# A change to a kernel

A Trainium2 kernel in Tile for eight cores. Each change is traced through the code before it is run; then its result is given, and at the end why.

## The inputs

From the reference program:

~~~python
D_MODEL = 1024
BATCH = 1
SEQ = 512
DEPTH = 2
CHUNK = 64
N_EVEN = (DEPTH + 1) // 2
N_ODD = DEPTH // 2
D_MIX = D_MODEL
D_A = D_MIX // 2
A_HEADS = 8
A_HEAD_DIM = D_A // A_HEADS
A_CONV = 4
LRU_C = 8.0
D_B = D_MIX // 2
B_GROUPS = 8
B_GROUP_DIM = D_B // B_GROUPS
SGU_BLOCK = 128
N_HEADS = 16
HEAD_DIM = D_MODEL // N_HEADS
N_PREV_CHUNKS = 8
BAND = (N_PREV_CHUNKS + 1) * CHUNK
MAX_REL = 256
N_REL = 2 * MAX_REL + 1
D_FF = 2752
FFN_CONV = 3
EPS = 1e-6
NEG_INF = -1e30
kernel_name = "hybrid_rglru_sgu_bandattn_convffn"
~~~

The reference program's inputs, by name, type and shape, before any split over the cores:

~~~text
x: bfloat16 [1, 512, 1024]
norm_ab: bfloat16 [1, 1024]
w_in_ab: bfloat16 [1, 1024, 2048]
lru_conv_w: bfloat16 [1, 4, 512]
lru_conv_b: bfloat16 [1, 512]
lru_gate_r_w: bfloat16 [1, 8, 64, 64]
lru_gate_r_b: bfloat16 [1, 512]
lru_gate_i_w: bfloat16 [1, 8, 64, 64]
lru_gate_i_b: bfloat16 [1, 512]
lru_lambda: bfloat16 [1, 512]
sgu_ln_g: bfloat16 [1, 512]
sgu_ln_b: bfloat16 [1, 512]
sgu_w: bfloat16 [1, 8, 128, 128]
sgu_b: bfloat16 [1, 8, 128]
w_out_ab: bfloat16 [1, 1024, 1024]
norm_attn: bfloat16 [1, 1024]
w_qkv: bfloat16 [1, 1024, 3072]
rel_bias: bfloat16 [1, 16, 513]
w_o: bfloat16 [1, 1024, 1024]
norm_ffn: bfloat16 [2, 1024]
ffn_w_up: bfloat16 [2, 1024, 5504]
ffn_conv_w: bfloat16 [2, 3, 5504]
ffn_conv_b: bfloat16 [2, 5504]
ffn_w_down: bfloat16 [2, 2752, 1024]
norm_final: bfloat16 [1024]
~~~

## The kernel

This version passes the check below. Parts that the changes do not touch are left out, as marked.

~~~python
from concourse import mybir
import concourse.bass as bass
from concourse.masks import make_identity
ALL8 = ("core_a", "core_b", "hbm")
GROUPS = [list(range(8))]
PIECES = [(0, 256), (256, 512)]
T = 512
KT = 8
FF = 344
FFT = [128, 128, 88]
PAD = 4
LRU_C = 8.0
EPS = 1e-6
BF = mybir.dt.bfloat16
F16 = mybir.dt.float16
F32 = mybir.dt.float32
F32R = mybir.dt.float32r
I32 = mybir.dt.int32
AF = mybir.ActivationFunctionType
ALU = mybir.AluOpType
AX = mybir.AxisListType
def input_shard_spec():
# ... lines 23 to 42 left out
class K:
    def __init__(self, tc, ins, outs):
        self.tc = tc
        self.nc = tc.nc
        self.ins = {k: v[:] for k, v in ins.items()}
        self.out = outs[0]
    def rstd(self, out, ms):
        self.nc.gpsimd.tensor_tensor(out, ms, self.powc[:, 0:1].broadcast_to(list(ms.shape)), ALU.pow)
    def row_diag(self, j, rstd):
        nt = (PIECES[j][1] - PIECES[j][0]) // 128
        dg = self.work.tile([128, nt, 128], F32R, tag="dg", name="dg")
        for t in range(nt):
            self.nc.vector.tensor_scalar(dg[:, t, :], self.ident[:], rstd[:, t : t + 1], None, ALU.mult)
        return dg
    def row_bcast(self, rb, j, dg, tag="misc", bufs=2):
        nc = self.nc
        s, e = PIECES[j]
        n = e - s
        psb = self.ps.tile([128, n], F32, tag=tag, bufs=bufs, name="psb")
        for t in range(n // 128):
            nc.tensor.matmul(
                psb[:, t * 128 : (t + 1) * 128], lhsT=self.ones_r[:], rhs=dg[:, t, :], start=True, stop=True
            )
        nc.scalar.copy(rb[:, PAD + s : PAD + e], psb[:])
    def load(self):
        nc, ins = self.nc, self.ins
        W = self.wpool
        dma = nc.sync.dma_start
        x = ins["x"][0]
        self.xin = W.tile([128, 4, 1024], BF, name="xin")
        self.w_in = W.tile([128, KT, 256], BF, name="w_in")
        self.w_in16 = W.tile([128, KT, 256], F16, name="w_in16")
        self.w_out = W.tile([128, KT, 128], BF, name="w_out")
        self.w_o = W.tile([128, KT, 128], BF, name="w_o")
        self.w_qkv = W.tile([128, KT, 3, 128], BF, name="w_qkv")
        self.w_up = [W.tile([128, KT, 2, FF], BF, name=f"w_up{l}") for l in range(2)]
        self.w_dn = [W.tile([128, 3, KT, 128], BF, name=f"w_dn{l}") for l in range(2)]
        self.xs = W.tile([128, 4, 128], BF, name="xs")
        self.prA = W.tile([8, 128], BF, name="prA")
        self.prN = W.tile([8, 128], BF, name="prN")
        self.prB = W.tile([4, 128], BF, name="prB")
        self.prC = W.tile([16, FF], BF, name="prC")
        self.gates = W.tile([65, 2, 64], BF, name="gates")
        self.sguw = W.tile([128, 128], BF, name="sguw")
        self.bsrow = W.tile([1, 128], BF, name="bsrow")
        self.lnb_b = W.tile([128, 64], BF, name="lnb_b")
        self.relraw = W.tile([2, 513], BF, name="relraw")
        self.reltab = W.tile([2, 640], BF, name="reltab")
        self.relr = W.tile([128, 2, 512], BF, name="relr")
        self.relw = W.tile([128, 2, 512], BF, name="relw")
        prA, prB = self.prA, self.prB
        adma = nc.scalar.dma_start
        nc.vector.memset(prA[:], 0.0)
        g = nc.gpsimd.dma_start
        g(out=prA[0:4, 0:64], in_=ins["lru_conv_w"][0])
        g(out=prA[4:5, 0:64], in_=ins["lru_conv_b"])
# ... lines 99 to 119 left out
        wo = ins["w_out_ab"][0]
        dma(out=self.w_out[0:64, :, :], in_=wo[0:512, :].rearrange("(r p) c -> p r c", p=64))
        dma(out=self.w_out[64:128, :, :], in_=wo[512:1024, :].rearrange("(r p) c -> p r c", p=64))
        self.load_up(0, 0)
        dma(out=prB[0:1, :], in_=ins["norm_attn"])
# ... lines 125 to 131 left out
    def load2(self):
        ins = self.ins
        g = self.nc.gpsimd.dma_start
        g(out=self.gates[64:65, 1, :], in_=ins["lru_gate_i_b"])
        g(out=self.sguw[:], in_=ins["sgu_w"][0, 0])
        g(out=self.bsrow[:], in_=ins["sgu_b"][0])
        g(out=self.lnb_b[:], in_=ins["sgu_ln_b"].broadcast_to([128, 64]))
    def load_rel(self):
        nc = self.nc
        nc.gpsimd.tensor_copy(self.reltab[:, 255:639], self.relraw[:, 512:128:-1])
        nc.gpsimd.tensor_copy(self.reltab[:, 0:255], self.relraw[:, 512:513].broadcast_to([2, 255]))
        scr = nc.dram_tensor("rel_scratch", [2, 640], BF)
        nc.sync.dma_start(out=scr[:, 0:639], in_=self.reltab[:, 0:639])
        for h in range(2):
            nc.sync.dma_start(out=self.relr[:, h, :], in_=bass.AP(scr, h * 640, [[1, 128], [1, 512]]))
        self.flip = self.wpool.tile([128, 128], BF, name="flip")
        nc.gpsimd.memset(self.flip[:], 0.0)
        nc.gpsimd.affine_select(
            out=self.flip[:], in_=self.flip[:], compare_op=ALU.not_equal, fill=1.0, base=-127,
            pattern=[[1, 128]], channel_multiplier=1,
        )
    def gated(self, after, **kw):
        d = self.nc.sync.dma_start(**kw)
        if after is not None:
            self.tc.add_manual_dep(
                d.ins, after.ins.name,
                mybir.DependencyInfo(mybir.DependencyClass.Sync, mybir.DependencyReason.DATA),
                reason="keep bulk loads behind the exchange",
            )
        return d
    def load_up(self, l, g, after=None):
        self.gated(
            after,
            out=self.w_up[l][:, :, g, :],
            in_=self.ins["ffn_w_up"][l, :, bass.ds(self.pid * FF + 2752 * g, FF)].rearrange(
                "(t p) c -> p t c", p=128
            ),
        )
    def load_dn(self, l, after=None):
        wd = self.ins["ffn_w_down"][l].rearrange("(r q) c -> q r c", q=FF)
        for t in range(3):
            self.gated(
                after, out=self.w_dn[l][0 : FFT[t], t, :, :], in_=wd[t * 128 : t * 128 + FFT[t], :, :]
            )
    def load_wo(self, after=None):
        ins = self.ins
        self.gated(after, out=self.w_o[:], in_=ins["w_o"][0].rearrange("(r p) c -> p r c", p=128))
    def load_dn0(self, after):
        self.load_dn(0, after)
    def load_attn(self, after=None):
        nc, ins = self.nc, self.ins
        for s in range(3):
            self.gated(
                after,
                out=self.w_qkv[:, :, s, :],
                in_=ins["w_qkv"][0, :, bass.ds(self.pid * 128 + 1024 * s, 128)].rearrange(
                    "(t p) c -> p t c", p=128
                ),
            )
    def prep(self):
        nc = self.nc
        W = self.wpool
        self.ident = W.tile([128, 128], BF, name="ident")
        make_identity(nc, self.ident[:])
        self.zw = W.tile([128, 256], BF, name="zw")
        nc.vector.memset(self.zw[:], 0.0)
    def warm(self, count):
        if count:
            ps = self.ps.tile([128, 256], F32, tag="acc", bufs=2, name="pswarm")
            for _ in range(2 * count):
                self.nc.tensor.matmul(ps[:], lhsT=self.zw[:, 0:128], rhs=self.zw[:], start=True, stop=True)
    def prep_more(self):
        nc = self.nc
        W = self.wpool
        self.ident16 = W.tile([128, 128], F16, name="ident16")
        nc.vector.tensor_copy(self.ident16[:], self.ident[:])
        self.powc = W.tile([128, 1], F32, name="powc")
        nc.vector.memset(self.powc[:, 0:1], -0.5)
        self.tiny = W.tile([64, 1], F32, name="tiny")
        nc.vector.memset(self.tiny[:], 1e-30)
        self.ones = W.tile([1, 64], BF, name="ones")
        nc.vector.memset(self.ones[:], 1.0)
        self.mean1 = W.tile([128, 1], BF, name="mean1")
        nc.vector.memset(self.mean1[:], 1.0 / 1024)
        self.ones_r = W.tile([128, 128], F32R, name="ones_r")
        nc.vector.memset(self.ones_r[:].bitcast(F32), 1.0)
        self.xT = W.tile([128, KT, PAD + T], BF, name="xT")
        nc.vector.memset(self.xT[:, :, 0:PAD], 0.0)
        self.rb = [W.tile([128, PAD + T], F32, name=f"rb{i}") for i in range(2)]
        for b in self.rb:
            nc.vector.memset(b[:, 0:PAD], 0.0)
        self.ac = W.tile([65, T], F16, name="ac")
        nc.vector.memset(self.ac[64:65, :], 1.0)
        for st in range(2):
            nc.vector.memset(self.x_recv[st][0][:, :, 0:1], 0.0)
    def prep2(self):
        nc = self.nc
        W = self.wpool
        pst = self.ps.tile([128, 8], BF, tag="misc", bufs=2, name="pstn")
        nc.tensor.transpose(pst[:], self.prN[:], self.ident[0:8, 0:8])
        self.pn = W.tile([128, 8], F32, name="pn")
        nc.vector.tensor_copy(self.pn[:], pst[:])
    def fold(self, c0, c1):
        self.nc.vector.tensor_tensor(
            self.w_in16[:, :, c0:c1], self.w_in[:, :, c0:c1],
            self.pn[:].unsqueeze(2).broadcast_to([128, KT, c1 - c0]), ALU.mult,
        )
    def prep3(self):
        nc = self.nc
        W = self.wpool
        pst = self.ps.tile([128, 8], BF, tag="acc", bufs=2, name="pst")
        nc.tensor.transpose(pst[:], self.prA[:], self.ident[0:8, 0:8])
        self.pa = W.tile([128, 8], F32, name="pa")
        nc.vector.tensor_copy(self.pa[:], pst[:])
    def prep3_sp(self):
        nc, pa = self.nc, self.pa
        W = self.wpool
        sp = W.tile([64, 8], F32, name="sp")
        lam = pa[0:64, 5:6]
        nc.vector.tensor_scalar(sp[:, 0:1], lam, -1.0, None, ALU.mult)
        nc.vector.tensor_tensor(sp[:, 3:4], lam, sp[:, 0:1], ALU.min)
        nc.vector.tensor_scalar(sp[:, 4:5], sp[:, 0:1], 0.0, None, ALU.max)
        nc.scalar.activation(sp[:, 1:2], sp[:, 3:4], AF.Exp)
        nc.scalar.activation(sp[:, 2:3], sp[:, 1:2], AF.Ln, bias=1.0)
        nc.scalar.preload_act_table_set("gelu_apprx_tanh_and_others")
        self.sp = sp
    def prep3_tail(self):
        nc, sp = self.nc, self.sp
        nc.vector.tensor_tensor(sp[:, 6:7], sp[:, 4:5], sp[:, 2:3], ALU.add)
        nc.vector.tensor_scalar(sp[:, 5:6], sp[:, 6:7], 0.25 * LRU_C, None, ALU.mult)
        nc.vector.tensor_scalar(sp[:, 7:8], sp[:, 6:7], -0.5 * LRU_C, None, ALU.mult)
    def prep4(self):
        nc = self.nc
        W = self.wpool
        psw = self.ps.tile([128, 128], BF, tag="misc", bufs=2, name="psw")
        nc.tensor.transpose(psw[:], self.sguw[:], self.ident[:])
        self.swT = W.tile([128, 128], BF, name="swT")
        nc.vector.tensor_copy(self.swT[:], psw[:])
        nc.vector.memset(self.swT[64:128, 0:64], 0.0)
        psc = self.ps.tile([128, 128], F32, tag="misc", bufs=2, name="psc")
        nc.tensor.matmul(psc[64:128, :], lhsT=self.lnb_b[:], rhs=self.swT[:], start=True, stop=False)
        nc.tensor.matmul(
            psc[64:128, :], lhsT=self.ones[0:1, 0:64], rhs=self.bsrow[:], start=False, stop=True
        )
        self.sguC = W.tile([128, 128], F32, name="sguC")
        nc.vector.tensor_copy(self.sguC[64:128, :], psc[64:128, :])
    def prep_res(self):
        nc = self.nc
        self.xres = self.wpool.tile([128, T], F32, name="xres")
        psx = self.ps.tile([128, T], BF, tag="acc", bufs=2, name="psx")
        for t in range(4):
            nc.tensor.transpose(psx[:, t * 128 : (t + 1) * 128], self.xs[:, t, :], self.ident[:])
        nc.vector.tensor_copy(self.xres[:], psx[:])
        pst = self.ps.tile([128, 52], BF, tag="acc", bufs=2, name="pstb")
        for t in range(3):
            nc.tensor.transpose(
                pst[0 : FFT[t], t * 16 : (t + 1) * 16], self.prC[:, t * 128 : t * 128 + FFT[t]],
                self.ident[0:16, 0:16],
            )
        nc.tensor.transpose(pst[:, 48:52], self.prB[:], self.ident[0:4, 0:4])
        self.pc = self.wpool.tile([128, 52], F32, name="pc")
        nc.vector.tensor_copy(self.pc[:, 0:32], pst[:, 0:32])
        nc.vector.tensor_copy(self.pc[0 : FFT[2], 32:48], pst[0 : FFT[2], 32:48])
        nc.vector.tensor_copy(self.pc[:, 48:52], pst[:, 48:52])
        for r0, r1, c0, c1 in ((0, 128, 1, 32), (0, FFT[2], 33, 48)):
            v = self.pc[r0:r1, c0:c1:2]
            nc.vector.tensor_scalar(v, v, 0.5, None, ALU.mult)
    def prep_bias(self):
        nc = self.nc
        for h in range(2):
            psf = self.ps.tile([128, 512], F32, tag="up", bufs=4, name="psf")
            nc.tensor.matmul(psf[:], lhsT=self.flip[:], rhs=self.relr[:, h, :], start=True, stop=True)
            nc.scalar.activation(self.relw[:, h, :], psf[:], AF.Copy, scale=-1.0)
        nc.gpsimd.memset(self.relw[0:64, :, 448:512], 1e30)
    def first_sq(self, t, eng):
        nc = self.nc
        acc = self.ss0[:, t : t + 1]
        junk = self.work.tile([128, 1024], BF, tag="asb", name="junk")
        if eng == "a":
            nc.scalar.activation(junk[:], self.xin[:, t, :], AF.Square, scale=1.0 / 32, accum_out=acc)
        else:
            nc.vector.tensor_tensor_reduce(
                junk[:], self.xin[:, t, :], self.xin[:, t, :], 1.0 / 1024, 0.0, ALU.mult, ALU.add, acc
            )
    def first_rstd(self, j):
        t0, t1 = PIECES[j][0] // 128, PIECES[j][1] // 128
        ss = self.ss0[:, t0:t1]
        rstd = self.small.tile([128, t1 - t0], F32, tag="fn_r", name="rstd")
        self.nc.vector.tensor_scalar(ss, ss, EPS, None, ALU.add)
        self.rstd(rstd[:], ss)
        return rstd
    def first_T(self, j, tag, bufs):
# ... lines 324 to 329 left out
        for k0 in range(0, KT, kpb):
            pst = self.ps.tile([128, kpb, n], BF, tag=tag, bufs=bufs, name="pstx")
# ... lines 332 to 340 left out
    def mixer_mm(self, j, part):
        nc = self.nc
        s, e = PIECES[j]
        n = e - s
        nt = n // 128
        xT = self.xT
        if part == "v":
            ps = self.ps.tile([128, nt, 64], F32, tag="acc", bufs=2, name="psv")
            for t in range(nt):
                for k in range(KT):
                    nc.tensor.matmul(
                        ps[:, t, :],
                        lhsT=xT[:, k, PAD + s + t * 128 : PAD + s + (t + 1) * 128],
                        rhs=self.w_in16[:, k, 192:256],
                        start=k == 0,
                        stop=k == KT - 1,
                    )
        else:
            c0, c1, halo = (0, 128, 3) if part == "z" else (128, 192, 0)
            ps = self.ps.tile([128, n + halo], F32, tag="up", bufs=4, name="psz")
            for k in range(KT):
                nc.tensor.matmul(
                    ps[0 : c1 - c0, :], lhsT=self.w_in16[:, k, c0:c1], rhs=xT[:, k, PAD + s - halo : PAD + e],
                    start=k == 0, stop=k == KT - 1,
                )
        self.mx[j]["ps" + part] = ps
    def mixer_v(self, j, rstd):
        nc = self.nc
        s, e = PIECES[j]
        n = e - s
        nt = n // 128
        st = self.mx[j]
        W = self.work
        gv = W.tile([128, nt, 64], F32, tag="gv", name="gv")
        for t in range(nt):
            nc.scalar.activation(gv[:, t, :], st["psv"][:, t, :], AF.Gelu_apprx_tanh, scale=rstd[:, t : t + 1])
        st["gv"] = gv
    def mixer_ln(self, j):
        nc = self.nc
        nt = (PIECES[j][1] - PIECES[j][0]) // 128
        gv = self.mx[j]["gv"]
        lnst = self.keep.tile([128, nt, 6], F32, name=f"lnst{j}")
        for t in range(nt):
            nc.vector.bn_stats(lnst[:, t, :], gv[:, t, :])
        self.bcast(self.ln_recv[j][:], lnst[:].rearrange("p t f -> p (t f)"))
    def mixer_z(self, j):
        s, e = PIECES[j]
        z = self.work.tile([128, e - s + 3], F32, tag="mz", name="mz")
        self.nc.vector.tensor_tensor(z[:], self.mx[j]["psz"][:], self.rb[1][:, PAD + s - 3 : PAD + e], ALU.mult)
        self.mx[j]["z"] = z
    def mixer_conv(self, j):
        nc = self.nc
        s, e = PIECES[j]
        n = e - s
        st = self.mx[j]
        W = self.work
        pa, z = self.pa, st["z"]
        c = W.tile([64, n], F32, tag="cva", bufs=1, name="cva")
        nc.vector.tensor_scalar(c[:], z[0:64, 3 : 3 + n], pa[0:64, 3:4], pa[0:64, 4:5], ALU.mult, ALU.add)
        c2 = W.tile([64, n], F32, tag="cvb", bufs=1, name="cvb")
        nc.vector.scalar_tensor_tensor(c2[:], z[0:64, 2 : 2 + n], pa[0:64, 2:3], c[:], ALU.mult, ALU.add)
        c3 = W.tile([64, n], F32, tag="cvc", bufs=1, name="cvc")
        nc.vector.scalar_tensor_tensor(c3[:], z[0:64, 1 : 1 + n], pa[0:64, 1:2], c2[:], ALU.mult, ALU.add)
        self.mixer_ln(j)
        ac = self.ac
        nc.vector.scalar_tensor_tensor(ac[0:64, s:e], z[0:64, 0:n], pa[0:64, 0:1], c3[:], ALU.mult, ALU.add)
    def mixer_psr(self, j):
        s, e = PIECES[j]
        psr = self.ps.tile([64, 2, e - s], F32, tag="misc", bufs=2, name="psr")
        for g in range(2):
            self.nc.tensor.matmul(
                psr[:, g, :], lhsT=self.gates[:, g, :], rhs=self.ac[:, s:e], start=True, stop=True
            )
        self.mx[j]["psr"] = psr
    def mixer_gelu(self, j):
        nc = self.nc
        s, e = PIECES[j]
        n = e - s
        st = self.mx[j]
        W = self.work
        z = st["z"]
        gu = W.tile([128, n], F32, tag="gu", name="gu")
        nc.scalar.activation(gu[64:128, :], z[64:128, 3 : 3 + n], AF.Gelu_apprx_tanh)
        st.update(gu=gu)
    def mixer_gelu_a(self, j):
        nc = self.nc
        s, e = PIECES[j]
        n = e - s
        st = self.mx[j]
        W = self.work
        zg = W.tile([64, n], F32, tag="mzg", name="mzg")
        nc.vector.tensor_tensor(zg[:], st["psg"][0:64, :], self.rb[1][0:64, PAD + s : PAD + e], ALU.mult)
        ga = W.tile([64, n], F32, tag="ga", name="ga")
        nc.scalar.activation(ga[:], zg[:], AF.Gelu_apprx_tanh)
        st.update(ga=ga)
    def mixer_gates_a(self, j):
        nc = self.nc
        s, e = PIECES[j]
        n = e - s
        st = self.mx[j]
        W = self.work
        sp = self.sp
        psr = st["psr"]
        th = W.tile([64, 2, n], F32, tag="th", bufs=1, name="th")
        nc.scalar.activation(th[:], psr[:], AF.Tanh, scale=0.5)
        tt = W.tile([64, n], F32, tag="tt", bufs=1, name="tt")
        nc.scalar.activation(tt[:], th[:, 0, :], AF.Tanh, bias=sp[:, 5:6], scale=sp[:, 5:6])
        st.update(th=th, tt=tt)
    def mixer_gates_b(self, j):
        nc = self.nc
        s, e = PIECES[j]
        n = e - s
        st = self.mx[j]
        W = self.work
        sp = self.sp
        th, tt = st["th"], st["tt"]
        nc.scalar.preload_act_table_set("natural_log_exp_and_others")
        lg = W.tile([64, n], F32, tag="llg", bufs=1, name="llg")
        nc.scalar.activation(lg[:], tt[:], AF.Ln, bias=self.tiny[:], scale=0.25)
        a = W.tile([64, n], F32, tag="la", bufs=1, name="la")
        nc.scalar.activation(a[:], th[:, 0, :], AF.Exp, bias=sp[:, 7:8], scale=sp[:, 7:8])
        sq = W.tile([64, n], F32, tag="lsq", bufs=1, name="lsq")
        nc.scalar.activation(sq[:], lg[:], AF.Exp, scale=0.5)
        st.update(a=a, sq=sq)
    def mixer_ix(self, j):
        nc = self.nc
        s, e = PIECES[j]
        n = e - s
        st = self.mx[j]
        W = self.work
        th = st["th"]
        ix = W.tile([64, n], F32, tag="lix", bufs=1, name="lix")
        nc.vector.scalar_tensor_tensor(ix[:], th[:, 1, :], 1.0, self.ac[0:64, s:e], ALU.add, ALU.mult)
        st["ix"] = ix
    def mixer_scan(self, j):
        nc = self.nc
        s, e = PIECES[j]
        n = e - s
        st = self.mx[j]
        W = self.work
        a, sq, ix = st["a"], st["sq"], st["ix"]
        ia = W.tile([64, n], F32, tag="lia", bufs=1, name="lia")
        nc.vector.scalar_tensor_tensor(ia[:], a[:], 1.0, ix[:], ALU.add, ALU.mult)
        self.mixer_sgu_m(j)
        u = W.tile([64, n], F32, tag="lu", bufs=1, name="lu")
        nc.vector.tensor_tensor(u[:], ia[:], sq[:], ALU.mult)
        h = self.hs
        init = 0.0 if s == 0 else h[:, s - 1 : s]
        nc.vector.tensor_tensor_scan(h[:, s:e], a[:], u[:], init, ALU.mult, ALU.add)
        y = self.ypay[j]
        nc.vector.tensor_tensor(y[0:64, :], h[:, s:e], st["ga"][:], ALU.mult)
        self.bcast(self.y_recv[j][:], y)
    def mixer_sgu(self, j):
        nc = self.nc
        s, e = PIECES[j]
        n = e - s
        nt = n // 128
        W = self.work
        st = self.mx[j]
        mv = self.small.tile([128, nt, 2], F32, tag="mv", name="mv")
        rv = self.ln_recv[j][:].rearrange("p r (t f) -> p r t f", f=6)
        for t in range(nt):
            self.arrived = nc.vector.bn_aggr(mv[:, t, :], rv[:, :, t, :])
        rstd = self.small.tile([128, nt], F32, tag="lnr", name="lnr")
        nc.vector.tensor_scalar(rstd[:], mv[:, :, 1], EPS, None, ALU.add)
        self.rstd(rstd[:], rstd[:])
        st["ln"] = mv, rstd
    def mixer_vn(self, j):
        nc = self.nc
        s, e = PIECES[j]
        nt = (e - s) // 128
        st = self.mx[j]
        mv, rstd = st["ln"]
        vn = self.work.tile([128, nt, 64], F16, tag="vn", name="vn")
        for t in range(nt):
            nc.vector.tensor_scalar(
                vn[:, t, :], st["gv"][:, t, :], mv[:, t, 0:1], rstd[:, t : t + 1], ALU.subtract, ALU.mult
            )
        st["vn"] = vn
    def mixer_sgu_mm(self, j):
        nc = self.nc
        s, e = PIECES[j]
        n = e - s
        nt = n // 128
        W = self.work
        st = self.mx[j]
        vn = st["vn"]
        psm = self.ps.tile([128, n], F32, tag="misc", bufs=2, name="psm")
        for t in range(nt):
            nc.tensor.matmul(
                psm[64:128, t * 128 : (t + 1) * 128], lhsT=vn[:, t, :], rhs=self.swT[:], start=True, stop=True
            )
        st["psm"] = psm
    def mixer_sgu_m(self, j):
# ... lines 535 to 538 left out
        W = self.work
# ... lines 540 to 542 left out
        m = W.tile([128, n], F32, tag="sgm", name="sgm")
# ... lines 544 to 550 left out
        )
        nc.gpsimd.tensor_tensor(y[64:128, :], m[64:128, :], st["gu"][64:128, :], ALU.mult)
    def sem(self):
        self.nsem += 1
        return self.cc.sems[self.nsem - 1]
    def bcast(self, recv, src):
        sem = self.sem()
        self.cc.remote_dma_broadcast_einops(
            recv, src[:], remote_sem=sem, repeat="R p f -> S p R f"
        )
        trig = self.nc.cur_bb.bb.instructions[-1]
        self.cc.wait_inc(sem, 16, acquire=[recv])
        return trig
    def proj_out(self, j, recv, w):
        nc = self.nc
        s, e = PIECES[j]
        ps = self.ps.tile([128, e - s], F32, tag="acc", bufs=2, name="pso")
        for r in range(8):
            nc.tensor.matmul(ps[:], lhsT=w[:, r, :], rhs=recv[:, r, :], start=r == 0, stop=r == 7)
        return ps
    def resid(self, j, ps, stage, gcol):
        nc = self.nc
        s, e = PIECES[j]
        n = e - s
        xr = self.xres[:, s:e]
        nc.vector.tensor_tensor(xr, xr, ps[:], ALU.add)
        g = self.pc[:, gcol : gcol + 1]
        sq = self.work.tile([128, n], BF, tag="sq", name="sq")
        if stage == 0 and j == 0:
            nc.gpsimd.tensor_tensor(sq[:], xr, xr, ALU.mult)
        else:
            nc.scalar.activation(sq[:], xr, AF.Square)
        pay = self.xpay[stage][j]
        if stage < 3:
            nc.vector.tensor_scalar(pay[:, 0 : n // 2].bitcast(BF), xr, g, None, ALU.mult)
            return sq, None
        xg = self.work.tile([128, n], BF, tag="xgf", name="xgf")
        nc.vector.tensor_scalar(xg[:], xr, g, None, ALU.mult)
        return sq, xg
    def send_x(self, j, stage, sqxg):
        nc = self.nc
        sq, xg = sqxg
        s, e = PIECES[j]
        n = e - s
        nt = n // 128
        pay = self.xpay[stage][j]
        pss = self.ps.tile([128, nt], F32, tag="misc", bufs=2, name="pss")
        for t in range(nt):
            nc.tensor.matmul(
                pss[:, t : t + 1], lhsT=sq[:, t * 128 : (t + 1) * 128], rhs=self.mean1[:],
                start=True, stop=True,
            )
        if xg is not None:
            pst = self.ps.tile([128, n], BF, tag="misc", bufs=2, name="pstf")
            for t in range(nt):
                nc.tensor.transpose(
                    pst[:, t * 128 : (t + 1) * 128], xg[:, t * 128 : (t + 1) * 128], self.ident[:]
                )
            nc.scalar.copy(pay[:, 0 : n // 2].bitcast(BF), pst[:])
        nc.vector.tensor_scalar(pay[:, n // 2 : n // 2 + nt], pss[:], EPS / 8, None, ALU.add)
        return self.bcast(self.x_recv[stage][j][:, :, 1:], pay)
    def norm_stats(self, j, stage):
        nc = self.nc
        s, e = PIECES[j]
        n = e - s
        nt = n // 128
        recv = self.x_recv[stage][j]
        ss = self.small.tile([128, nt], F32, tag="nss", name="nss")
        self.arrived = nc.vector.tensor_reduce(
            ss[:], recv[:, :, 1 + n // 2 : 1 + n // 2 + nt].rearrange("p r t -> p t r"), AX.X, ALU.add
        )
        rstd = self.small.tile([128, nt], F32, tag="nrs", name="nrs")
        self.rstd(rstd[:], ss[:])
        return rstd
    def norm_in(self, j, stage):
        recv = self.x_recv[stage][j]
        rstd = self.norm_stats(j, stage)
        if j > 0 and stage != 1:
            m = (PIECES[j - 1][1] - PIECES[j - 1][0]) // 2
            self.nc.vector.tensor_copy(recv[:, :, 0:1], self.x_recv[stage][j - 1][:, :, m : m + 1])
        return rstd
    def ffn_up(self, l, stage, pending, bulk=None):
        nc = self.nc
        rb = self.rb[stage % 2]
        W = self.work
        items = [(j, t, g) for j in range(len(PIECES)) for t in range(3) for g in range(2)]
        st = {}
        trig = {}
        def col(t, g, i):
            m = FFT[t]
            c = t * 16 + ((3 * l + i) * 2 + g if i < 3 else 12 + 2 * l + g)
            return self.pc[0:m, c : c + 1]
        def mm(i):
            j, t, g = items[i]
            n = PIECES[j][1] - PIECES[j][0]
            m = FFT[t]
            ps = self.ps.tile([128, n + 2], F32, tag="up", bufs=4, name="psup")
            for k in range(KT):
                nc.tensor.matmul(
                    ps[0:m, :],
                    lhsT=self.w_up[l][:, k, g, t * 128 : t * 128 + m],
                    rhs=self.x_recv[stage][j][:, k, 0 : 1 + n // 2].bitcast(BF),
                    start=k == 0,
                    stop=k == KT - 1,
                )
            st["ps", i] = ps
        def scale(i):
            j, t, g = items[i]
            s, e = PIECES[j]
            n = e - s
            m = FFT[t]
            ps = st.pop(("ps", i))
            z = W.tile([128, n + 2], F16, tag="fz", bufs=4, name="fz")
            nc.vector.tensor_tensor(z[0:m, :], ps[0:m, :], rb[0:m, PAD + s - 2 : PAD + e], ALU.mult)
            a = W.tile([128, n], F16, tag="fa", name="fa")
            nc.scalar.activation(
                a[0:m, :], z[0:m, 2 : 2 + n], AF.Identity, bias=col(t, g, 3), scale=col(t, g, 2)
            )
            b = W.tile([128, n], F16, tag="fb", bufs=4, name="fb")
            nc.scalar.activation(b[0:m, :], z[0:m, 1 : 1 + n], AF.Copy, scale=col(t, g, 1))
            st["z", i] = (z, a, b, n)
        def tap(i):
            _, t, g = items[i]
            m = FFT[t]
            z, a, b, n = st["z", i]
            c0 = W.tile([128, n], F16, tag="fc0", bufs=3, name="fc0")
            nc.vector.scalar_tensor_tensor(
                c0[0:m, :], z[0:m, 0:n], col(t, g, 0), a[0:m, :], ALU.mult, ALU.add
            )
            st["c0", i] = c0
        def add(i):
            _, t, g = items[i]
            m = FFT[t]
            z, a, b, n = st.pop(("z", i))
            c0 = st.pop(("c0", i))
            c = W.tile([128, n], F16, tag=f"fd{g}", bufs=3, name="fd")
            eng = nc.gpsimd if g == 1 and i < len(items) - 1 else nc.vector
            eng.tensor_tensor(c[0:m, :], c0[0:m, :], b[0:m, :], ALU.add)
            st["c", i] = c
            if g == 0:
                th = W.tile([128, n], F32, tag="fth", name="fth")
                nc.scalar.activation(th[0:m, :], c[0:m, :], AF.Tanh, scale=0.5)
                st["th", i] = th
        def gate(i):
            _, t, g = items[i]
            m = FFT[t]
            th, gt = st.pop(("th", i)), st.pop(("c", i))
            sg = W.tile([128, 256], F16, tag="fsg", name="fsg")
            nc.vector.scalar_tensor_tensor(sg[0:m, :], th[0:m, :], 1.0, gt[0:m, :], ALU.add, ALU.mult)
            st["sg", i] = sg
        def hidden(i):
            j, t, g = items[i]
            m = FFT[t]
            sg, ut = st.pop(("sg", i)), st.pop(("c", i + 1))
            h = self.hpay[l][j][t]
            eng = nc.gpsimd if i < len(items) - 2 else nc.vector
            eng.tensor_tensor(h[:], sg[0:m, :], ut[0:m, :], ALU.mult)
            trig[j, t] = self.bcast(self.h_recv[l][j][t][:], h)
        n = len(items)
        r0 = self.norm_in(0, stage)
        bulk[0](self.arrived)
        r1 = dg = None
        for i in range(n + 2):
            if i < n:
                if i == 6:
                    self.row_bcast(rb, 1, dg)
                if i == 0:
                    pending[0]()
                mm(i)
                if i == 0:
                    self.row_bcast(rb, 0, self.row_diag(0, r0))
                if i == 1:
                    pending[1]()
                scale(i)
                if i == 0:
                    continue
            late = i >= n
            if i - 1 < n:
                tap(i - 1)
            if not late and i % 2 == 1 and i >= 3:
                gate(i - 3)
            if i - 1 < n:
                add(i - 1)
            if not late and i % 2 == 1 and i >= 3:
                hidden(i - 3)
            if late and i == n + 1:
                gate(n - 2)
                hidden(n - 2)
            if i == 2:
                r1 = self.norm_in(1, stage)
                bulk[1](self.arrived)
            if i == 3:
                dg = self.row_diag(1, r1)
        return trig
    def ffn_down(self, j, l, mid=None):
        nc = self.nc
        s, e = PIECES[j]
        n = e - s
        ps = self.ps.tile([128, n], F32, tag="acc", bufs=2, name="psd")
        for t in range(3):
            m = FFT[t]
            recv = self.h_recv[l][j][t]
            for r in range(8):
                nc.tensor.matmul(
                    ps[:], lhsT=self.w_dn[l][0:m, t, r, :], rhs=recv[:, r, :],
                    start=(t == 0 and r == 0), stop=(t == 2 and r == 7),
                )
            if t == 0 and mid is not None:
                mid()
        return ps
    def qk_mm(self, j, stage, mid=None):
        nc = self.nc
        n = PIECES[j][1] - PIECES[j][0]
        xg = self.x_recv[stage][j]
        pq = self.ps.tile([128, 2, n], F32, tag="acc", bufs=2, name="psqk")
        for i in range(2):
            for k in range(KT):
                nc.tensor.matmul(
                    pq[:, i, :], lhsT=self.w_qkv[:, k, i, :], rhs=xg[:, k, 1 : 1 + n // 2].bitcast(BF),
                    start=k == 0, stop=k == KT - 1,
                )
            if i == 0 and mid is not None:
                mid()
        return pq
    def qk_scale(self, j, stage, pq):
        nc = self.nc
        s, e = PIECES[j]
        rb = self.rb[stage % 2][:, PAD + s : PAD + e]
        nc.vector.scalar_tensor_tensor(self.qT[:, s:e], pq[:, 0, :], -0.125, rb, ALU.mult, ALU.mult)
        nc.vector.tensor_tensor(self.kT[:, s:e], pq[:, 1, :], rb, ALU.mult)
    def v_mm(self, j, stage, rstd):
# ... lines 782 to 784 left out
        for t in range(s // 128, e // 128):
            ps = self.ps.tile([128, 128], F32, tag="up", bufs=4, name="psv2")
# ... lines 787 to 793 left out
    def attn_scores(self, qt):
        nc = self.nc
        W = self.work
        w = (qt + 1) * 128
        mx = self.small.tile([128, 6], F32, tag="amx", bufs=4, name="amx")
        p = W.tile([128, 2, w], F16, tag=f"ap{qt}", bufs=1, name="ap")
        for h in range(2):
            hp = slice(h * 64, (h + 1) * 64)
            pss = self.ps.tile([128, w], F32, tag="up", bufs=4, name="pssc")
# ... lines 803 to 806 left out
            sb = W.tile([128, 512], F32, tag="asb", name="asb")
# ... lines 808 to 816 left out
    def attn_norm(self, pm):
        p, mx = pm
        self.nc.vector.reciprocal(mx[:, 4:6], mx[:, 2:4])
        for h in range(2):
            self.nc.vector.tensor_scalar(p[:, h, :], p[:, h, :], mx[:, 4 + h : 5 + h], None, ALU.mult)
    def attn_T(self, qt, pm, mid=None):
        nc = self.nc
        if mid is not None:
            mid()
        p, _ = pm
        w = (qt + 1) * 128
        out = []
        for h in range(2):
            pst = self.ps.tile([128, w], F16, tag="misc", bufs=2, name="pstp")
            for b in range(qt + 1):
                nc.tensor.transpose(
                    pst[:, b * 128 : (b + 1) * 128], p[:, h, b * 128 : (b + 1) * 128], self.ident16[:]
                )
            pt = self.work.tile([128, 512], F16, tag="apt", bufs=4, name="apt")
            if h == 0:
                nc.scalar.copy(pt[:, 0:w], pst[:])
            else:
                nc.vector.tensor_copy(pt[:, 0:w], pst[:])
            out.append(pt)
        return out
    def attn_pv(self, qt, pts):
        nc = self.nc
        pso = self.ps.tile([128, 128], F32, tag="acc", bufs=2, name="psov")
        for h in range(2):
            hp = slice(h * 64, (h + 1) * 64)
            for b in range(qt + 1):
                nc.tensor.matmul(
                    pso[hp, :], lhsT=self.vt[:, b, hp], rhs=pts[h][:, b * 128 : (b + 1) * 128],
                    start=b == 0, stop=b == qt,
                )
        j = next(j for j, (s, e) in enumerate(PIECES) if s <= qt * 128 < e)
        s, e = PIECES[j]
        nc.vector.tensor_copy(self.opay[j][:, qt * 128 - s : (qt + 1) * 128 - s], pso[:])
        if (qt + 1) * 128 == e:
            self.bcast(self.o_recv[j][:], self.opay[j])
    def final(self, j):
# ... lines 858 to 863 left out
        for t in range(nt):
            fo = self.work.tile([128, 8, 128], BF, tag="asb", name="fo")
# ... lines 866 to 871 left out
    def build(self):
        tc, nc = self.tc, self.nc
        NP = len(PIECES)
# ... lines 875 to 882 left out
        ):
            kp = self.keep
            ln = [e - s for s, e in PIECES]
            self.ln_recv = [kp.tile([128, 8, ln[j] // 128 * 6], F32, name=f"lnr{j}") for j in range(NP)]
            self.ypay = [kp.tile([128, ln[j]], F16, name=f"yp{j}") for j in range(NP)]
            self.y_recv = [kp.tile([128, 8, ln[j]], F16, name=f"yr{j}") for j in range(NP)]
            xw = [n // 2 + n // 128 for n in ln]
            self.xpay = [[kp.tile([128, xw[j]], F32, name=f"xp{st}_{j}") for j in range(NP)] for st in range(4)]
            xr = [[kp.tile([128, 8, 1 + xw[j]], F32, name=f"xr{st}_{j}") for j in range(NP)] for st in range(2)]
            self.x_recv = [xr[0], xr[1], xr[0], xr[1]]
            self.hpay = [[[kp.tile([FFT[t], ln[j]], F16, name=f"hp{l}_{j}_{t}") for t in range(3)] for j in range(NP)] for l in range(2)]
            hr = [[kp.tile([FFT[t], 8, ln[j]], F16, name=f"hr{j}_{t}") for t in range(3)] for j in range(NP)]
            self.h_recv = [hr, hr]
            self.opay = [kp.tile([128, ln[j]], F16, name=f"op{j}") for j in range(NP)]
            self.o_recv = self.y_recv
            self.qT = kp.tile([128, T], F16, name="qT")
            self.kT = kp.tile([128, T], F16, name="kT")
            self.vt = kp.tile([128, 4, 128], F16, name="vt")
            self.hs = kp.tile([64, T], F32, name="hs")
            shared = [*self.ln_recv, *self.y_recv]
            shared = [t[:] for t in shared]
            for st in range(2):
                shared += [t[:, :, 1:] for t in self.x_recv[st]]
            for j in range(NP):
                shared += [t[:] for t in hr[j]]
            nsem = (1 + 1 + 4 + 6 + 1) * NP
            with tc.collective(replica_groups=GROUPS, shared_outs=shared, sems=nsem) as self.cc:
                E = mybir.EngineType
                with tc.manual_schedule(engines={E.PE, E.Activation, E.DVE, E.Pool}):
                    self.body()
    def body(self):
        nc = self.nc
        self.ss0 = self.wpool.tile([128, 4], F32, name="ss0")
        nc.scalar.preload_act_table_set("natural_log_exp_and_others")
        self.prep()
        self.load()
        self.prep_more()
        self.warm(6)
        self.prep2()
        TA = self.first_T(0, "misc", 2)
        self.warm(8)
        self.first_sq(0, "a")
        self.first_sq(1, "v")
        nc.scalar.copy(*[v[:] for v in TA[0]])
        nc.vector.tensor_copy(*[v[:] for v in TA[1]])
        r0 = self.first_rstd(0)
        self.load2()
        self.fold(0, 64)
        self.fold(64, 128)
        dg0 = self.row_diag(0, r0)
        self.mixer_mm(0, "z")
        self.row_bcast(self.rb[1], 0, dg0)
        self.fold(192, 256)
        self.prep3()
        self.mixer_z(0)
        self.first_sq(2, "a")
        self.prep3_sp()
        self.fold(128, 192)
        self.mixer_mm(0, "v")
        self.mixer_v(0, r0)
        self.mixer_mm(0, "g")
        self.mixer_gelu(0)
        self.mixer_conv(0)
        self.prep3_tail()
        self.mixer_gelu_a(0)
        self.mixer_psr(0)
        self.mixer_gates_a(0)
        TB = self.first_T(1, "up", 4)
        self.first_sq(3, "v")
        self.mixer_ix(0)
        r1 = self.first_rstd(1)
        self.prep4()
        self.mixer_gates_b(0)
        nc.scalar.copy(*[v[:] for v in TB[1]])
        self.mixer_sgu(0)
        self.load_up(0, 1, self.arrived)
        dg1 = self.row_diag(1, r1)
        nc.vector.tensor_copy(*[v[:] for v in TB[0]])
        self.mixer_vn(0)
        self.row_bcast(self.rb[1], 1, dg1)
        self.mixer_sgu_mm(0)
        self.mixer_mm(1, "z")
        self.mixer_scan(0)
        nc.scalar.preload_act_table_set("gelu_apprx_tanh_and_others")
        self.mixer_mm(1, "v")
        self.mixer_z(1)
        self.mixer_v(1, r1)
        self.mixer_mm(1, "g")
        self.mixer_gelu(1)
        self.mixer_conv(1)
        self.mixer_gelu_a(1)
        self.mixer_psr(1)
        self.mixer_gates_a(1)
        self.load_rel()
        self.prep_res()
        self.mixer_ix(1)
        ps = self.proj_out(0, self.y_recv[0], self.w_out)
        sx = self.resid(0, ps, 0, 49)
        self.mixer_gates_b(1)
        nc.scalar.preload_act_table_set("exp_and_others")
        self.mixer_sgu(1)
        self.mixer_vn(1)
        self.mixer_sgu_mm(1)
        self.send_x(0, 0, sx)
        self.mixer_scan(1)
        self.prep_bias()
        sx = self.ffn(0, 0, 48, self.late_proj(self.y_recv[1], self.w_out, 0, 49), (self.load_dn0, self.load_attn))
        self.attn_all(sx)
        sx = self.ffn(1, 2, 51, self.late_proj(self.o_recv[1], self.w_o, 2, 50), (lambda a: None, lambda a: self.load_dn(1, a)))
        sx()
        for j in range(2):
            self.final(j)
    def late_proj(self, recv, w, stage, gcol):
        box = []
        def project():
            ps = self.proj_out(1, recv, w)
            box.append(self.resid(1, ps, stage, gcol))
        return project, lambda: self.send_x(1, stage, box[0])
    def attn_all(self, send_prev):
        rb = self.rb[1]
        dg0 = self.row_diag(0, self.nr0)
        def mid():
            self.row_bcast(rb, 0, dg0)
            send_prev()
        pq = self.qk_mm(0, 1, mid)
        self.qk_scale(0, 1, pq)
        self.v_mm(0, 1, self.nr0)
        r1 = self.norm_in(1, 1)
        self.load_wo(self.arrived)
        self.load_up(1, 0, self.arrived)
        self.load_up(1, 1, self.arrived)
        p0 = self.attn_scores(0)
        dg1 = self.row_diag(1, r1)
        p1 = self.attn_scores(1)
        self.attn_norm(p0)
        pq = self.qk_mm(1, 1)
        self.row_bcast(rb, 1, dg1, "up", 4)
        t0 = self.attn_T(0, p0, lambda: self.attn_norm(p1))
        t1 = self.attn_T(1, p1)
        self.attn_pv(0, t0)
        self.attn_pv(1, t1)
        self.qk_scale(1, 1, pq)
        self.v_mm(1, 1, r1)
        p2 = self.attn_scores(2)
        p3 = self.attn_scores(3)
        ps = self.proj_out(0, self.o_recv[0], self.w_o)
        self.attn_norm(p2)
        sx = self.resid(0, ps, 2, 50)
        t2 = self.attn_T(2, p2)
        self.attn_norm(p3)
        self.send_x(0, 2, sx)
        self.attn_pv(2, t2)
        t3 = self.attn_T(3, p3)
        self.attn_pv(3, t3)
    def ffn(self, l, stage, gcol, pending, bulk=None):
        self.ffn_up(l, stage, pending, bulk)
        ps0 = self.ffn_down(0, l)
        sx = self.resid(0, ps0, stage + 1, gcol)
        ps1 = self.ffn_down(1, l, lambda: self.send_x(0, stage + 1, sx))
        if stage + 1 < 3:
            self.nr0 = self.norm_in(0, stage + 1)
        sx1 = self.resid(1, ps1, stage + 1, gcol)
        return lambda: self.send_x(1, stage + 1, sx1)
def kernel(tc, ins, outs):
    K(tc, ins, outs).build()
~~~

## The check

Each version is built for the chip and then run in the instruction-level simulator with its race detector on. The run must end, and the outputs must be finite and agree with the reference within bounds. A version can fail by a data race, a semaphore race, a deadlock, NaN or inf, wrong values, a read of memory that it has not written, or a refusal by the build. The simulator fills memory that was never written with NaN and refuses most reads of bytes that still belong to an earlier tile. Tile gives a tile its slot at its first write; tiles of one tag take their slots in the order in which the code first writes them, while other ready work may be reordered; a deadlock over slots is found when the kernel is built.

## Change 1, to the kernel above

~~~diff
--- before.py
+++ after.py
@@ -231,8 +231,8 @@
         nc.tensor.transpose(pst[:], self.prN[:], self.ident[0:8, 0:8])
         self.pn = W.tile([128, 8], F32, name="pn")
         nc.vector.tensor_copy(self.pn[:], pst[:])
-    def fold(self, c0, c1):
-        self.nc.vector.tensor_tensor(
+    def fold(self, c0, c1, eng=None):
+        (eng or self.nc.vector).tensor_tensor(
             self.w_in16[:, :, c0:c1], self.w_in[:, :, c0:c1],
             self.pn[:].unsqueeze(2).broadcast_to([128, KT, c1 - c0]), ALU.mult,
         )
@@ -281,7 +281,9 @@
         psx = self.ps.tile([128, T], BF, tag="acc", bufs=2, name="psx")
         for t in range(4):
             nc.tensor.transpose(psx[:, t * 128 : (t + 1) * 128], self.xs[:, t, :], self.ident[:])
-        nc.vector.tensor_copy(self.xres[:], psx[:])
+        nc.scalar.copy(self.xres[:], psx[:])
+    def prep_pc(self):
+        nc = self.nc
         pst = self.ps.tile([128, 52], BF, tag="acc", bufs=2, name="pstb")
         for t in range(3):
             nc.tensor.transpose(
@@ -401,9 +403,9 @@
         nc.vector.scalar_tensor_tensor(c2[:], z[0:64, 2 : 2 + n], pa[0:64, 2:3], c[:], ALU.mult, ALU.add)
         c3 = W.tile([64, n], F32, tag="cvc", bufs=1, name="cvc")
         nc.vector.scalar_tensor_tensor(c3[:], z[0:64, 1 : 1 + n], pa[0:64, 1:2], c2[:], ALU.mult, ALU.add)
-        self.mixer_ln(j)
         ac = self.ac
         nc.vector.scalar_tensor_tensor(ac[0:64, s:e], z[0:64, 0:n], pa[0:64, 0:1], c3[:], ALU.mult, ALU.add)
+        self.mixer_ln(j)
     def mixer_psr(self, j):
         s, e = PIECES[j]
         psr = self.ps.tile([64, 2, e - s], F32, tag="misc", bufs=2, name="psr")
@@ -629,7 +631,7 @@
             m = (PIECES[j - 1][1] - PIECES[j - 1][0]) // 2
             self.nc.vector.tensor_copy(recv[:, :, 0:1], self.x_recv[stage][j - 1][:, :, m : m + 1])
         return rstd
-    def ffn_up(self, l, stage, pending, bulk=None):
+    def ffn_up(self, l, stage, pending, bulk, late):
         nc = self.nc
         rb = self.rb[stage % 2]
         W = self.work
@@ -712,34 +714,34 @@
         r1 = dg = None
         for i in range(n + 2):
             if i < n:
+                if i == late:
+                    pending[0]()
+                mm(i)
                 if i == 6:
                     self.row_bcast(rb, 1, dg)
                 if i == 0:
-                    pending[0]()
-                mm(i)
-                if i == 0:
                     self.row_bcast(rb, 0, self.row_diag(0, r0))
-                if i == 1:
+                if i == late + 1:
                     pending[1]()
                 scale(i)
                 if i == 0:
                     continue
-            late = i >= n
+            tail = i >= n
             if i - 1 < n:
                 tap(i - 1)
-            if not late and i % 2 == 1 and i >= 3:
+            if not tail and i % 2 == 1 and i >= 3:
                 gate(i - 3)
             if i - 1 < n:
                 add(i - 1)
-            if not late and i % 2 == 1 and i >= 3:
+            if not tail and i % 2 == 1 and i >= 3:
                 hidden(i - 3)
-            if late and i == n + 1:
+            if tail and i == n + 1:
                 gate(n - 2)
                 hidden(n - 2)
-            if i == 2:
+            if i == 2 + late:
                 r1 = self.norm_in(1, stage)
                 bulk[1](self.arrived)
-            if i == 3:
+            if i == 3 + late // 2 + late % 2:
                 dg = self.row_diag(1, r1)
         return trig
     def ffn_down(self, j, l, mid=None):
@@ -926,8 +928,9 @@
         nc.scalar.copy(*[v[:] for v in TA[0]])
         nc.vector.tensor_copy(*[v[:] for v in TA[1]])
         r0 = self.first_rstd(0)
+        self.fold(0, 64)
+        self.fold(128, 192, nc.gpsimd)
         self.load2()
-        self.fold(0, 64)
         self.fold(64, 128)
         dg0 = self.row_diag(0, r0)
         self.mixer_mm(0, "z")
@@ -937,7 +940,6 @@
         self.mixer_z(0)
         self.first_sq(2, "a")
         self.prep3_sp()
-        self.fold(128, 192)
         self.mixer_mm(0, "v")
         self.mixer_v(0, r0)
         self.mixer_mm(0, "g")
@@ -953,11 +955,13 @@
         r1 = self.first_rstd(1)
         self.prep4()
         self.mixer_gates_b(0)
+        self.warm(6)
         nc.scalar.copy(*[v[:] for v in TB[1]])
         self.mixer_sgu(0)
         self.load_up(0, 1, self.arrived)
         dg1 = self.row_diag(1, r1)
         nc.vector.tensor_copy(*[v[:] for v in TB[0]])
+        self.load_rel()
         self.mixer_vn(0)
         self.row_bcast(self.rb[1], 1, dg1)
         self.mixer_sgu_mm(0)
@@ -965,28 +969,31 @@
         self.mixer_scan(0)
         nc.scalar.preload_act_table_set("gelu_apprx_tanh_and_others")
         self.mixer_mm(1, "v")
+        self.prep_res()
+        self.prep_pc()
         self.mixer_z(1)
         self.mixer_v(1, r1)
         self.mixer_mm(1, "g")
         self.mixer_gelu(1)
         self.mixer_conv(1)
         self.mixer_gelu_a(1)
+        ps = self.proj_out(0, self.y_recv[0], self.w_out)
         self.mixer_psr(1)
+        sx = self.resid(0, ps, 0, 49)
         self.mixer_gates_a(1)
-        self.load_rel()
-        self.prep_res()
+        self.warm(6)
         self.mixer_ix(1)
-        ps = self.proj_out(0, self.y_recv[0], self.w_out)
-        sx = self.resid(0, ps, 0, 49)
         self.mixer_gates_b(1)
         nc.scalar.preload_act_table_set("exp_and_others")
+        self.send_x(0, 0, sx)
+        self.warm(4)
         self.mixer_sgu(1)
         self.mixer_vn(1)
         self.mixer_sgu_mm(1)
-        self.send_x(0, 0, sx)
+        self.warm(6)
         self.mixer_scan(1)
         self.prep_bias()
-        sx = self.ffn(0, 0, 48, self.late_proj(self.y_recv[1], self.w_out, 0, 49), (self.load_dn0, self.load_attn))
+        sx = self.ffn(0, 0, 48, self.late_proj(self.y_recv[1], self.w_out, 0, 49), (self.load_dn0, self.load_attn), 2)
         self.attn_all(sx)
         sx = self.ffn(1, 2, 51, self.late_proj(self.o_recv[1], self.w_o, 2, 50), (lambda a: None, lambda a: self.load_dn(1, a)))
         sx()
@@ -1034,8 +1041,8 @@
         self.attn_pv(2, t2)
         t3 = self.attn_T(3, p3)
         self.attn_pv(3, t3)
-    def ffn(self, l, stage, gcol, pending, bulk=None):
-        self.ffn_up(l, stage, pending, bulk)
+    def ffn(self, l, stage, gcol, pending, bulk, late=0):
+        self.ffn_up(l, stage, pending, bulk, late)
         ps0 = self.ffn_down(0, l)
         sx = self.resid(0, ps0, stage + 1, gcol)
         ps1 = self.ffn_down(1, l, lambda: self.send_x(0, stage + 1, sx))
~~~

### Trace

1. Hunks in order:
 - `fold` gains `eng`; it writes slices of `w_in16` and reads `w_in` and `pn`.
 - `prep_res` evacuates `psx` by `nc.scalar.copy`; its second half becomes `prep_pc` (tag "acc", tiles `pstb` and `pc`).
 - `mixer_conv` writes `ac` before `mixer_ln`.
 - `ffn_up` takes `late`; `pending` runs at i = late and late+1, `norm_in(1)` at 2+late, `row_diag` at 3+late//2+late%2, and `row_bcast` after `mm(6)`. The old local `late` becomes `tail`.
 - `body`: the folds are reordered, with columns 128:192 on gpsimd; `warm` calls are added (tag "acc"); `load_rel`, `prep_res`, `proj_out(0)`, `resid(0)` and `send_x(0,0)` move earlier; ffn 0 gets late = 2.
 - `ffn` passes `late=0` by default.

2. The gpsimd fold. The operands are `w_in16` (F16), `w_in` (BF) and `pn` (F32), all `wpool` tiles and so SBUF; the Trainium skill bars GpSimd only from PSUM. `pn` is written by `nc.vector.tensor_copy(self.pn[:], pst[:])` in `prep2`, earlier in program order. The three fold slices 0:64, 64:128 and 128:192 are disjoint, and 192:256 follows. The first reader of 128:192 is `mixer_mm(0,"g")`, later in the code, so Tile adds the cross-engine wait. On Pool the fold sits after the `pow` of `first_rstd(0)` and before `load2`; it depends only on the `w_in` load and `pn`. The lines that load `w_in` are left out, but `load()` is called before either placement. Nothing here waits on `load2`.

3. `ac` before `mixer_ln`. `mixer_ln` reads `gv` from `mixer_v`; `ac` reads `z` and `c3`. Neither uses the other's output, and the trigger order ln, then y is kept.

4. Tag "acc", two slots, in code order. warm(6) s0, warm(8) s1, `pst` s0, `psv`0 s1, new warm s0, `psv`1 s1, `psx` s0, `pstb` s0 again, then `pso`, warm, warm(4), warm(6) and the `pso` of the late projection.
 The new warm waits for `pst`'s copy to `pa`, which is long past. `psx` waits only for PE writes.

5. Does `pstb` deadlock? Its slot is freed by the reader of `psx`, `nc.scalar.copy(self.xres[:], psx[:])` in `prep_res`, which is called before `prep_pc`; the activations in `mixer_v(1)`, which free `psv`1, come later on ACT. PE therefore waits for that copy at the first `pstb` transpose, and DVE waits at the `pc` copies.
 ACT's work before `mixer_v(1)` is the `TB` copy, the `psb` copy, a table preload and `nc.scalar.copy(self.xres[:], psx[:])`. That copy needs the `psx` transposes, which stand before `pstb` on PE. `mixer_v(1)` itself needs `psv`1 (PE, earlier), `r1` (Pool, from `first_rstd(1)`) and a `gv` slot. The readers of `gv`0 are `bn_stats` and `mixer_vn(0)`, both earlier on DVE. It does not need `mixer_z(1)`, which DVE reaches only after `prep_pc`. So ACT proceeds, frees the slot with the copy of `psx`, and PE and DVE follow; no cycle forms.

6. The remaining "acc" waits. `pso` waits for the activations of `mixer_v(1)` or for the `pstb` copies, whichever frees a slot first. The warm after `gates_a(1)` waits for the `pstb` copies. warm(4) waits for `pso`'s reader `nc.vector.tensor_tensor(xr, xr, ps[:], ALU.add)`, already issued on DVE before `mixer_ix(1)`. Each awaited reader comes earlier in code.

7. Tag "misc", two slots: `psb`1, `psm`0, `psr`1, `pss`(0,0), `psm`1, ffn `psb`0, `pss` of the late send, ffn `psb`1. `psr`1 follows the scalar copy of `psb`1. `pss` takes the slot of `psm`0, whose use belongs to `mixer_scan(0)`; the `mixer_sgu_m` lines are partly left out, but the call is earlier. `psm`1 needs `psr`1's Tanh, issued in `gates_a(1)`. `pss`(0,0) is read by `nc.vector.tensor_scalar(pay[...], pss[:], ...)` in `send_x` itself, so ffn `psb`0 gets its slot.

8. Tag "up", four slots: `psz`0, `psg`0, `TB`0, `TB`1, `psz`1, `psg`1, `psf`, `psf`, then `psup`. Every predecessor's reader precedes the reuse. In ffn, `mm(4)` waits for `scale(0)` and `mm(6)` for `scale(2)`, both issued. Moving `row_bcast` behind `mm(6)` leaves `rb` written before `scale(6)`, its first reader for piece 1; the two halo columns come from piece 0's broadcast.

9. The early `resid(0)`. It reads `xres`, written by ACT in `prep_res`, and column 49 of `pc`, written by `nc.vector.tensor_copy(self.pc[:, 48:52], pst[:, 48:52])` in `prep_pc`; both are called before it. `sq` is made on gpsimd from SBUF and read by `send_x(0,0)`, with no other "sq" tile between. `proj_out(0)` waits for `y_recv[0]`, whose broadcast all cores issue in `mixer_scan(0)`, before anything that waits for it.

10. ffn with late = 2, by hand. i=0: `mm`, `row_bcast(0)`, `scale`. i=1: `mm(1)`, `scale(1)`, tap and add of 0. i=2: the projection from `y_recv[1]`, `resid(1)`, `mm(2)`. i=3: `mm(3)`, `send_x(1,0)`, then `gate(0)` and `hidden(0)`. i=4: at the end `r1 = self.norm_in(1, stage)`, then 3+1+0 = 4 makes `dg` after `r1` is set. i=6: `mm(6)` reads `x_recv[0][1]` including column 0, copied at i=4 from column 128 of piece 0; then `row_bcast(rb, 1, dg)`. i=13: `gate(10)`, `hidden(10)`.
 With late = 0 the places are 0, 1, 2 and 3, as before. `tail` replaces every use of the old boolean.

11. Can `norm_in(1)` block the cores against each other? Its DVE reduce waits for x data that every core sends at i=3, from instructions earlier on PE, ACT and DVE. Pool work before that trigger is only the i=1 add, which needs no later exchange.

12. Semaphores. The broadcast sequence is ln0, y0, ln1, x(0,0), y1, x(0,1), h...; x(0,1) is still traced before `hidden(0)` at i=3. The total is 2+2+8+12+2 = 26, equal to 13·`NP`. Each broadcast takes its own semaphore.

13. Reuse of remote buffers. `o_recv` is `y_recv`; is piece 1 read late enough to be overwritten? A peer's o broadcast follows its receipt of the stage 1 x data, which this core sends only after ffn 0, hence after the i=2 projection. The stage 2 writes into `x_recv[0]` likewise need data sent after the stage 0 reads.

14. `load_rel` earlier. `reltab`, `flip` and the DRAM scratch are written with the same internal order, and `prep_bias` is still later. `relraw` is loaded in lines left out of `load`, which was called long before. `load_up(0, 1, ...)` ahead of it on the sync queue is gated by a `bn_aggr` already traced.

15. Forecast. No fault follows from the printed lines. The riskiest new access is the `pstb` write into `psx`'s slot; it closes because `nc.scalar.copy(self.xres[:], psx[:])` depends on nothing behind `pstb` on PE or DVE. A pass is expected, with residual doubt about the unseen pool sizes.

Verdict before the run: it passes the check (chance of passing: 88 in 100).

### Result

The version passed the check.

## Why change 1 passed

A near version read memory that it had not written, or went out of bounds:

~~~text
concourse.bass_interp.WorkerFailure: Worker process crashed during simulation: 1 (exit code 1), 6 (exit code 1), 7 (exit code 1), 8 (exit code 1)
Worker 1 raised RuntimeError: Attempt to read data for sbuf tensor xr0_1_124 (id: 21) accessed memory that's uninitialized
(The other workers' errors are in this exception's `raised`, and on stderr.)
~~~

From that version to this one:

~~~diff
--- before.py
+++ after.py
@@ -715,9 +715,9 @@
         for i in range(n + 2):
             if i < n:
-                if i == 6:
-                    self.row_bcast(rb, 1, dg)
                 if i == late:
                     pending[0]()
                 mm(i)
+                if i == 6:
+                    self.row_bcast(rb, 1, dg)
                 if i == 0:
                     self.row_bcast(rb, 0, self.row_diag(0, r0))
@@ -739,8 +739,8 @@
                 gate(n - 2)
                 hidden(n - 2)
-            if i == 2 + late // 2:
+            if i == 2 + late:
                 r1 = self.norm_in(1, stage)
                 bulk[1](self.arrived)
-            if i == 3 + late // 2:
+            if i == 3 + late // 2 + late % 2:
                 dg = self.row_diag(1, r1)
         return trig
@@ -994,5 +994,5 @@
         self.mixer_scan(1)
         self.prep_bias()
-        sx = self.ffn(0, 0, 48, self.late_proj(self.y_recv[1], self.w_out, 0, 49), (self.load_dn0, self.load_attn), 3)
+        sx = self.ffn(0, 0, 48, self.late_proj(self.y_recv[1], self.w_out, 0, 49), (self.load_dn0, self.load_attn), 2)
         self.attn_all(sx)
         sx = self.ffn(1, 2, 51, self.late_proj(self.o_recv[1], self.w_o, 2, 50), (lambda a: None, lambda a: self.load_dn(1, a)))
~~~

The most fragile place is the stage-0, piece-1 exchange in `ffn_up`. `cc.wait_inc(sem, 16, acquire=[recv])` executes nothing itself; of the accesses of `recv`, it makes only those traced after it wait for the count. That rule comes from the collective's settled behaviour. So `send_x(1, 0)`, run by `pending[1]()` at `i == late + 1`, must be traced before `norm_in(1, stage)`.

Here `late` is 2: the send comes at i=3, and `if i == 2 + late:` puts the read at the end of i=4. With `late=0` the trips are 1 and 2. So the read always comes one trip after the send.

The near version passed 3 and tested `i == 2 + late // 2`, so the read came at i=3 and the send at i=4. The reduce had no announced count to wait for. The message names `xr0_1`, which is `x_recv[0][1]`, and calls it uninitialized. It does not name the instruction; likely it is the `tensor_reduce` in `norm_stats`, the first read there.

By hand, either the two new conditions together or `late` = 2 alone would restore the order (not run): 3 gives send 4, read 5; the old condition with 2 gives both at i=3, send first. With 3 the `row_diag` condition must change too, since the old one gives i=4, where `r1` is still `None`.

On a chip. No chip run of this version is shown, and a pass in the simulator leaves that open.

The trace in hindsight. Step 10 decided it: it counted the send at i=3 and the read at i=4. It did not state that, of a buffer's accesses, an acquire binds only the later ones, and step 15 ranked the `pstb` slot riskiest instead.

Step 11 is false in "Pool work before that trigger is only the i=1 add": the `pow` of `norm_in(0, stage)`, the `prep_bias` memset and earlier Pool work also precede it. By step 10's trips the i=1 add is `add(0)`, which runs on DVE; Pool's is `add(1)`, at i=2. None of this Pool work needs a later exchange, so its conclusion stands.

Step 5 lists ACT's work although part of `mixer_sgu_m` is left out; steps 7 and 8 lean on left-out lines of `mixer_sgu_m` and `first_T`. The pass settles for the build that the pools fit and no slot cycle exists.

To carry over. When a parameter moves a broadcast and its first receive-buffer read to different loop trips, compute both trips for every value passed and check that the broadcast with its `acquire=` is traced before the read.
